# A change to a kernel

A Trainium2 kernel in raw Bass. Each change is traced through the code before it is run; then its result is given, and at the end why.

## The inputs

From the reference program:

~~~python
D_MODEL = 1024
BATCH = 1
SEQ = 256
DEPTH = 2
N_MIXERS = 4
D_FF = 2816
NORM_EPS = 1e-6
ROPE_THETA = 500000.0
ROPE_FRACTION = 4
BLOCK = 128
NEG_INF = -1e30
SWA_HEADS = 16
SWA_KV_HEADS = 2
SWA_HEAD_DIM = 64
SWA_WINDOW = 128
GDN_HEADS = 8
GDN_HEAD_DIM = 128
GDN_CONV = 4
GDN_CHUNK = 64
SSD_D_INNER = 2 * D_MODEL
SSD_HEAD_DIM = 64
SSD_HEADS = SSD_D_INNER // SSD_HEAD_DIM
SSD_GROUPS = 4
SSD_STATE = 128
SSD_CONV = 4
SSD_CHUNK = 128
DIL_PATTERN = ((128, 1), (512, 4), (2048, 16))
DIL_HEADS = 16
DIL_KV_HEADS = 4
DIL_HEAD_DIM = 64
kernel_name = "hybrid_interleaved_swa_gdn_ssd_dilated"
~~~

The reference program's inputs, by name, type and shape:

~~~text
x: float32 [1, 256, 1024]
positions: int32 [1, 256]
l0_norms: float32 [6, 1024]
l0_ffn_w_in: float32 [2, 1024, 5632]
l0_ffn_w_out: float32 [2, 2816, 1024]
a_w_in: float32 [1024, 1280]
a_b_in: float32 [1280]
a_sinks: float32 [16]
a_w_out: float32 [1024, 1024]
l1_norms: float32 [6, 1024]
l1_ffn_w_in: float32 [2, 1024, 5632]
l1_ffn_w_out: float32 [2, 2816, 1024]
b_w_in: float32 [1024, 4112]
b_conv_w: float32 [4, 3072]
b_A_log: float32 [8]
b_dt_bias: float32 [8]
b_norm: float32 [128]
b_w_out: float32 [1024, 1024]
l2_norms: float32 [6, 1024]
l2_ffn_w_in: float32 [2, 1024, 5632]
l2_ffn_w_out: float32 [2, 2816, 1024]
c_w_in: float32 [1024, 5152]
c_conv_w: float32 [4, 3072]
c_conv_b: float32 [3072]
c_dt_bias: float32 [32]
c_A_log: float32 [32]
c_D: float32 [32]
c_norm: float32 [2048]
c_w_out: float32 [2048, 1024]
l3_norms: float32 [6, 1024]
l3_ffn_w_in: float32 [2, 1024, 5632]
l3_ffn_w_out: float32 [2, 2816, 1024]
d_w_in: float32 [1024, 4608]
d_w_out: float32 [1024, 1024]
~~~

## The kernel

This version passes the check below. Parts that the changes do not touch are left out, as marked.

~~~python
from contextlib import ExitStack
import numpy as np
import concourse.bass as bass
from concourse import mybir
F32 = mybir.dt.float32
F32R = mybir.dt.float32r
I32 = mybir.dt.int32
ALU = mybir.AluOpType
ACT = mybir.ActivationFunctionType
AX = mybir.AxisListType
P = 128
D = 1024
KT = D // P
TT = 2
S = TT * P
DFF = 2816
EPS = 1e-6
FC = 256
STEPS = DFF // FC
SLOTS = 3
UNIT = 2048
NH, KVH, DH = 16, 2, 64
GQ = NH // KVH
QC, QKVC = NH * DH, (NH + 2 * KVH) * DH
ROT = DH // 4
HALF = ROT // 2
NEG = -1e30
GH, GD = 8, 128
HG = 4
NG = GH // HG
TAPS = 4
CT = 3 * GH
LEVELS = 7
STAGES = ["ffn", "swa", "ffn", "ffn", "gdn", "ffn"]
UNITS = {"ffn": 3 * STEPS, "swa": 9, "gdn": 21}
INPUTS = {"ffn": 1, "swa": 2, "gdn": 2}
UBASE = [sum(UNITS[s] for s in STAGES[:n]) for n in range(len(STAGES) + 1)]
TBASE = [sum(INPUTS[s] for s in STAGES[:n]) for n in range(len(STAGES) + 1)]
OUT_INPUTS = [TBASE[n] + 1 for n, s in enumerate(STAGES) if s != "ffn"]
FFN_OF = {n: i for i, n in enumerate(n for n, s in enumerate(STAGES) if s == "ffn")}
COEF = [0.5, 1.0, 0.5, 0.5, 1.0, 0.5]
CHUNKS = {1: (1024, "k"), 2: (1536, "k"), 3: (0, "q"), 4: (512, "q"), 5: (2048, "v"), 6: (2560, "v"),
          7: (3072, "z"), 8: (3584, "z")}
PROJ_UNITS = 17
TWO_PI = 2 * np.pi
PI_BELOW = 3.1415925
def build(nc, x, positions, l0_norms, l0_ffn_w_in, l0_ffn_w_out, a_w_in, a_b_in, a_sinks, a_w_out,
# ... lines 48 to 51 left out
    with ExitStack() as ctx:
        def sb(name, shape, dt=F32):
            return ctx.enter_context(nc.sbuf_tensor(name, shape, dt))
        def sem(name):
            return ctx.enter_context(nc.semaphore(name))
# ... lines 57 to 64 left out
        xg = sb("x_gained", [P, TT, D])
# ... lines 66 to 68 left out
        ident = sb("ident", [P, P])
# ... lines 70 to 91 left out
        small = sb("gdn_small", [P, 20, TT, GH])
        PS = ctx.enter_context(nc.psum_tensor("banks", [P, 8, 512], F32))
        def view(at, *shape):
            n = int(np.prod(shape))
            v = arena[:, at:at + n]
            if len(shape) == 2:
                v = v.rearrange("p (a b) -> p a b", a=shape[0])
            if len(shape) == 3:
                v = v.rearrange("p (a b c) -> p a b c", a=shape[0], b=shape[1])
            return v
# ... lines 102 to 109 left out
        pr = view(6400, 3, 384)
# ... lines 111 to 117 left out
        vb = view(2048, TT, D)
        khat = view(4096, TT, D)
# ... lines 120 to 124 left out
        zs = view(12288, TT, D)
# ... lines 126 to 128 left out
        NM = view(15360, 2, 512)
        rT = view(16384, 4, S)
        R1 = view(16384, 2, 512)
        vn1v = [view(8192 + 512 * hg, 512) for hg in range(NG)]
        a1v = [view(9216 + 512 * hg, 512) for hg in range(NG)]
        kbTv = view(10240, TT, D)
        ov = [khat[:, 0, :], vb[:, 0, :]]
        lasth, lastl = xh[:, KT - 2:KT, :], xl[:, KT - 2:KT, :]
        baT = cacc[0:2 * GH, 0, :]
        gpair = {kind: view(11264, D) for kind in ("ffn", "swa")}
        gpair["gdn"] = vb[:, 1, :]
# ... lines 140 to 145 left out
        w_hi, w_lo, w_used = sem("w_hi"), sem("w_lo"), sem("w_used")
        ident_built, tables = sem("ident_built"), sem("tables_built")
        xg_ready, xT_ps, xT_hi, xT_lo = sem("xg_ready"), sem("xT_psum"), sem("xT_hi"), sem("xT_lo")
# ... lines 149 to 156 left out
        sp_ready, qkv_ready, rope_ready = sem("swa_proj"), sem("qkv_ready"), sem("rope_ready")
        sT_ps, sT_done = sem("qkT_psum"), sem("qkT_done")
# ... lines 159 to 172 left out
        qss_done, rq_done, v_done, z_done, zn_done, kd_done = (
            sem("q_sumsq"), sem("q_scale"), sem("v_beta"), sem("z_silu"), sem("z_normed"), sem("k_decayed"))
# ... lines 175 to 177 left out
        y_ps, y_cp, wt_ps, wt_done = sem("y_psum"), sem("y_copied"), sem("wt_psum"), sem("wt_updated")
        c3 = {k: sem("c3_" + k) for k in ("vn0p", "vn0", "o0p", "o0", "s1p", "s1", "zp", "r1", "ap", "a1",
                                         "vn1p", "vn1", "bp", "o1")}
        osq, oss_done, ro_done = sem("o_squared"), sem("o_sumsq"), sem("o_scale")
        def own(eng, s):
            n = [0]
            def link(ins, wait=True):
                n[0] += 1
                ins.then_inc(s, 1)
                if wait:
                    eng.wait_ge(s, n[0])
                return n[0]
            return link
        def tile_done(eng, t, first, n, used):
            if t == 0:
                eng.wait_ge(first, n)
            else:
                eng.wait_ge(w_used, used)
        def order(ti, m):
            return (m % 2, m // 2) if ti in OUT_INPUTS else (m // 2, m % 2)
        def bc(ap, n):
            return ap.unsqueeze(2).to_broadcast([P, ap.shape[1], n])
        def rows(ap, n):
            return ap.unsqueeze(1).to_broadcast([P, n, ap.shape[1]])
        def heads(ap, n=HG):
            return ap.rearrange("p (h d) -> p h d", h=n)
# ... lines 204 to 206 left out
            def slot(u, c, halves):
                if not (isinstance(u, int) and u < SLOTS):
                    sp.wait_ge(w_lo, u - SLOTS + 1)
                for dst, src in halves(raw[:, c % SLOTS, :]):
                    sp.dma_start(dst, src).then_inc(raw_in[c % SLOTS], 16)
            def up(w, j, k0):
                v = w.rearrange("(k p) (s n) -> p k s n", p=P, s=2)
                at = bass.ds(j * FC, FC)
                return lambda r: [(r.rearrange("p (k s n) -> p k s n", k=4, s=2)[:, :, s, :], v[:, k0:k0 + 4, s, at])
                                  for s in range(2)]
            def down(w, r0):
                return lambda r: [(r[:, k * D:(k + 1) * D], w[bass.ds(r0 + k * P, P), :]) for k in range(2)]
            def block(w, k0, nk, c0, nc_):
                v = w.rearrange("(k p) n -> p k n", p=P)
                h = nk // 2
                return lambda r: [(r[:, q * h * nc_:(q + 1) * h * nc_].rearrange("p (k n) -> p k n", k=h),
                                   v[:, k0 + q * h:k0 + (q + 1) * h, c0:c0 + nc_]) for q in range(2)]
            def ffn(base, wi, wo):
                slot(base, 0, up(wi, 0, 0))
                slot(base + 1, 1, up(wi, 0, 4))
                with sp.Fori(1, STEPS) as j:
                    slot(base + j * 3 - 1, 2, up(wi, j, 0))
                    slot(base + j * 3, 0, up(wi, j, 4))
                    slot(base + j * 3 + 1, 1, down(wo, j * FC - FC))
                slot(base + 3 * STEPS - 1, 2, down(wo, (STEPS - 1) * FC))
# ... lines 232 to 254 left out
        def _(pool):
            link = own(pool, pool_own)
            def gain_load(g):
                src = (l0_norms if g < 6 else l1_norms)[g % 6]
                pool.dma_start(gain[:, g % 2, :], src.partition_broadcast(P)).then_inc(gain_in[g % 2], 16)
            def select(v, op, fill, base, pattern, mult):
                link(pool.affine_select(out=v, in_=v, compare_op=op, fill=fill, base=base, pattern=pattern,
                                        channel_multiplier=mult))
            gain_load(0)
            gain_load(1)
            pool.memset(mhalf[:], -0.5)
            pool.memset(ones[:], 1.0)
            link(pool.memset(ident[:], 0.0))
# ... lines 268 to 286 left out
            for i in range(HALF):
                last = pool.memset(es[:, 0, i:i + 1], float(freq[i]))
            last.then_inc(tables, 1)
            def power(out, src, scale, shift, n, final=None):
                v = pwv[:, 0:n]
                link(pool.tensor_scalar(v, src, scale, shift, ALU.mult, ALU.add))
                ins = pool.tensor_tensor(out if final is None else v, v, mhalf[:, 0:n], ALU.pow)
                if final is not None:
                    link(ins)
                    ins = pool.tensor_scalar(out, v, final, None, ALU.mult)
                return ins
            def rope_group(t, c0, nh):
                v = qkv[:, t, c0:c0 + nh * DH].rearrange("p (h d) -> p h d", h=nh)
                x1, x2 = v[:, :, 0:HALF], v[:, :, HALF:ROT]
                tm = [rope[:, i, 0:nh * HALF].rearrange("p (h d) -> p h d", h=nh) for i in range(4)]
                c, s = rows(cs[:, t, :], nh), rows(sn[:, t, :], nh)
                pool.tensor_tensor(tm[0], x1, c, ALU.mult)
                pool.tensor_tensor(tm[1], x2, s, ALU.mult)
                pool.tensor_tensor(tm[2], x2, c, ALU.mult)
                link(pool.tensor_tensor(tm[3], x1, s, ALU.mult))
                pool.tensor_tensor(x1, tm[0], tm[1], ALU.subtract)
                return pool.tensor_tensor(x2, tm[2], tm[3], ALU.add)
# ... lines 309 to 332 left out
            def fl(i):
                return small[:, i, :, :].rearrange("p t h -> p (t h)")
            def gdn():
# ... lines 336 to 352 left out
                def decays():
                    pool.wait_ge(gc_done, 2)
                    pool.tensor_tensor(sm[10], sm[10], sm[9], ALU.subtract).then_inc(gdl, 1)
                    pool.wait_ge(gdl, 1)
                    pool.tensor_scalar(sm[13], sm[9], -1.0, None, ALU.mult).then_inc(gdl, 1)
# ... lines 358 to 384 left out
                for t in range(TT):
                    pool.tensor_tensor(heads(zs[:, t, :], GH), heads(zs[:, t, :], GH), rows(nrm[:], GH),
                                       ALU.mult).then_inc(zn_done, 1)
                pool.wait_ge(kT_ps, 8)
                pool.wait_ge(ekd_done, 1)
                pool.tensor_tensor(heads(khat[:, 1, :], GH), heads(khat[:, 0, :], GH),
                                   bc(small[:, 10, 0, :], GD), ALU.mult).then_inc(kd_done, 1)
                for q in range(4 * LEVELS):
                    level, b = divmod(q, 4)
# ... lines 394 to 400 left out
                        pool.wait_ge(y_ps, q - 5)
                    pool.tensor_tensor(heads(NM[:, q % 2, :]), heads(Nm[:, b, :]), rows(lvl[:, level, :], HG),
                                       ALU.mult).then_inc(nm_ready, 1)
                for t in range(TT):
                    pool.wait_ge(oss_done, t + 1)
                    power(small[:, 19, t, :], small[:, 18, t, :], 1.0 / GD, EPS, GH).then_inc(ro_done, 1)
                    pool.wait_ge(ro_done, t + 1)
            def base_of_next(n, kind):
                if kind == "gdn":
                    pool.wait_ge(c3["r1"], NG)
                pool.wait_ge(gain_in[0], 16 * (n + 2))
                pool.wait_ge(gain_in[1], 16 * (n + 1))
                pool.tensor_tensor(gpair[kind], gain[:, 0, :], gain[:, 1, :], ALU.mult).then_inc(base_ready, 1)
                pool.wait_ge(xT_ps, 4 * TBASE[n + 1])
                for t in range(TT):
                    pool.tensor_tensor(xg[:, t, :], xs[:, t, :], gain[:, 0, :], ALU.mult).then_inc(base_ready, 1)
            for n, kind in enumerate(stages):
                pool.wait_ge(xsq, TT * (n + 1))
                power(rstd[:], xss[:], 1.0 / D, EPS, TT).then_inc(rstd_ready, 1)
                pool.wait_ge(rstd_ready, n + 1)
                if n:
# ... lines 422 to 445 left out
        def _(act):
# ... lines 447 to 456 left out
            def hi(u, c, n=UNIT):
                if isinstance(u, int) and u >= total:
                    return
                third = (u - c % 3) // 3 if isinstance(u, int) else None
                act.wait_ge(raw_in[c % 3], 32 * (third + 1))
                if u >= SLOTS:
                    act.wait_ge(w_used, u - SLOTS + 1)
                act.activation(whi[:, c % 3, 0:n], raw[:, c % 3, 0:n], ACT.Copy).then_inc(w_hi, 1)
            def hi_loop(base, j, c):
                act.wait_ge(raw_in[c % 3], j * 32 + 32 * (base // 3 + c // 3 + 1))
                act.wait_ge(w_used, j * 3 + (base + c - SLOTS + 1))
                act.activation(whi[:, c % 3, :], raw[:, c % 3, :], ACT.Copy).then_inc(w_hi, 1)
            def turned(ti, m):
                t, h = order(ti, m)
                act.wait_ge(xT_ps, 4 * ti + m + 1)
                act.activation(xh[:, 4 * h:4 * h + 4, t * P:(t + 1) * P], heads(PS[:, 6 + h, :]),
                               ACT.Copy).then_inc(xT_hi, 1)
            def square_y(n, t):
                tile_done(act, t, y_ready, n + 1, UBASE[n + 1])
                act.wait_ge(xsq, TT * n + t + 1)
                act.activation(junk[:, t, :].rearrange("p (a b) -> p a b", a=2), PS[:, 2 * t:2 * t + 2, :],
                               ACT.Square, accum_out=yss[:, t:t + 1]).then_inc(ysq, 1)
# ... lines 479 to 506 left out
                def silu(j):
                    for t in range(TT):
                        if t == 0:
                            act.wait_ge(h_ready, j + (STEPS * f + 1))
                        elif isinstance(j, int):
                            act.wait_ge(w_used, base + (3 * j + 1 if j else 2))
                        else:
                            act.wait_ge(w_used, j * 3 + (base + 1))
                        act.activation(sg[:, t, :], PS[:, 4 + t, 0:FC], ACT.Silu,
                                       scale=rstd[:, t:t + 1]).then_inc(silu_done, 1)
                def turn(j, high=hTh[:, :, :]):
                    act.wait_ge(hT_ps, j + (STEPS * f + 1))
                    act.activation(high.rearrange("p k s -> p (k s)"), PS[:, 6, :], ACT.Copy).then_inc(hT_hi, 1)
# ... lines 520 to 540 left out
            def swa(n):
# ... lines 542 to 546 left out
                def turn(e):
                    act.wait_ge(sT_ps, e + 1)
                    if e == 0:
                        act.activation(kT.rearrange("p k s -> p (k s)"), PS[:, 6, :], ACT.Copy).then_inc(sT_done, 1)
                    else:
                        act.activation(qT[:, 2 * e - 2:2 * e, :].rearrange("p k s -> p (k s)"),
                                       PS[:, 6 + e % 2, :], ACT.Copy).then_inc(sT_done, 1)
                def sink_exp(kv):
                    act.wait_ge(snk_in, kv + 1)
                    v = es[:, :, kv * GQ:(kv + 1) * GQ]
                    act.activation(v, v, ACT.Exp).then_inc(es_done, 1)
# ... lines 558 to 560 left out
                for h in range(NH):
                    if h == 4:
                        hi(base + 7, 7)
                    if h == GQ + 1:
                        sink_exp(0)
                    if h == 2:
                        turn(3)
                        turn(4)
                    act.wait_ge(s_masked, 2 * h + 2)
# ... lines 570 to 581 left out
            def gdn(n):
                base = UBASE[n]
                def f(i):
                    return small[:, i, :, :]
# ... lines 586 to 656 left out
                for b in range(4):
                    act.wait_ge(t0_ps, b + 1)
                    act.activation(Tm[:, 4 * b:4 * b + 4, :], heads(PS[:, 6 + b % 2, :]), ACT.Copy).then_inc(t0_done, 1)
                for q in range(4 * (LEVELS - 1)):
                    act.wait_ge(y_ps, q + 1)
                    if q >= 2:
                        act.wait_ge(wt_ps, q - 1)
                    act.activation(Dm[:, q % 2, :], PS[:, q % 2, :], ACT.Copy).then_inc(y_cp, 1)
                for hg in range(NG):
                    act.wait_ge(c3["vn0p"], hg + 1)
                    act.activation(Dm[:, hg, :], PS[:, hg, :], ACT.Copy).then_inc(c3["vn0"], 1)
                for hg in range(NG):
                    act.wait_ge(c3["s1p"], hg + 1)
                    act.activation(NM[:, hg, :], PS[:, 4 + hg, :], ACT.Copy).then_inc(c3["s1"], 1)
                for hg in range(NG):
                    act.wait_ge(c3["vn1p"], hg + 1)
                    act.activation(vn1v[hg], PS[:, 2 + hg, :], ACT.Copy).then_inc(c3["vn1"], 1)
                for t in range(TT):
                    act.wait_ge(c3["o0"] if t == 0 else c3["o1"], NG)
                    act.activation(kbTv[:, t, :], ov[t], ACT.Square).then_inc(osq, 1)
                for m in range(4):
                    turned(TBASE[n] + 1, m)
                for c in range(20, 22):
# ... lines 680 to 686 left out
        def _(pe):
            def mm3(dst, sh, sl, wh, wl, start, stop):
                pe.matmul(dst, sh, wh, start=start, stop=False)
                pe.matmul(dst, sh, wl, start=False, stop=False)
                return pe.matmul(dst, sl, wh, start=False, stop=stop)
            def turn_x(ti, m):
                t, h = order(ti, m)
                pe.wait_ge(xg_ready, 4 * ti + m + 1)
                if t:
                    pe.wait_ge(xT_lo, 4 * ti + (m if ti in OUT_INPUTS else m - 1))
                for k in range(4):
                    last = pe.transpose(PS[:, 6 + h, k * P:(k + 1) * P],
                                        xg[:, t, (4 * h + k) * P:(4 * h + k + 1) * P], ident[:])
                last.then_inc(xT_ps, 1)
            def wide(c, t, bank, ncol, nk, k0, start, stop, ks=None):
                wh = whi[:, c % 3, 0:nk * ncol].rearrange("p (k n) -> p k n", k=nk)
                wl = wlo[:, c % 3, 0:nk * ncol].rearrange("p (k n) -> p k n", k=nk)
                for k in ks or range(nk):
                    tok = slice(t * P, (t + 1) * P)
                    last = mm3(bank, xh[:, k0 + k, tok], xl[:, k0 + k, tok], wh[:, k, :], wl[:, k, :],
                               start and k == 0, stop and k == nk - 1)
                return last
# ... lines 709 to 721 left out
            def begin(n):
                ti = TBASE[n]
                if n == 0:
                    turn_x(ti, 0)
                turn_x(ti, 1)
                pe.wait_ge(w_lo, UBASE[n] + 1)
                pe.wait_ge(xT_lo, 4 * ti + 1)
            def turn_next(n):
                if n + 1 < len(stages):
                    turn_x(TBASE[n + 1], 0)
            def ffn(n):
                f, base, ti = FFN_OF[n], UBASE[n], TBASE[n]
                def up(c, t, k0):
                    return wide(c, t, PS[:, 4 + t, :], 512, 4, k0, k0 == 0, k0 == 4)
                def turn(j):
                    pe.wait_ge(g_done, j * 2 + (2 * STEPS * f + 2))
                    for k in range(2):
                        for t in range(TT):
                            last = pe.transpose(PS[:, 6, k * S + t * P:k * S + (t + 1) * P],
                                                gated[:, t, k * P:(k + 1) * P], ident[:])
                    last.then_inc(hT_ps, 1)
                def up_step(j):
                    pe.wait_ge(w_lo, j * 3 + base)
                    for t in range(TT):
                        pe.wait_ge(g_done, j * 2 + (2 * STEPS * f + t - 1))
                        last = up(2, t, 0)
                    last.then_inc(w_used, 1)
                    turn(j - 1)
                    pe.wait_ge(w_lo, j * 3 + (base + 1))
                    up(0, 0, 4).then_inc(h_ready, 1)
                    up(0, 1, 4).then_inc(w_used, 1)
                def step(j, first):
                    up_step(j)
                    pe.wait_ge(w_lo, j * 3 + (base + 2))
                    pe.wait_ge(hT_lo, j + STEPS * f)
                    for t in range(TT):
                        last = down(1, t, hTh, hTl, first, False)
                    last.then_inc(w_used, 1)
                def first_tile():
                    up(0, 0, 0)
                    pe.wait_ge(w_lo, base + 2)
                    pe.wait_ge(xT_lo, 4 * ti + 2)
                    wide(1, 0, PS[:, 4, :], 512, 4, 4, False, False, (0, 1))
                    turn_x(ti, 2)
                    wide(1, 0, PS[:, 4, :], 512, 4, 4, False, True, (2, 3)).then_inc(h_ready, 1)
                    turn_x(ti, 3)
# ... lines 768 to 784 left out
                pe.wait_ge(hT_lo, STEPS * f + j + 1)
                down(2, 0, lasth, lastl, False, True).then_inc(y_ready, 1)
                down(1, 1, hTh, hTl, False, False).then_inc(w_used, 1)
                down(2, 1, lasth, lastl, False, True, (0,))
                turn_next(n)
                down(2, 1, lasth, lastl, False, True, (1,)).then_inc(w_used, 1)
            def out_proj(n, c0, turned=False):
                base, ti = UBASE[n], TBASE[n] + 1
                def part(i, t, ks=(0, 1)):
                    pe.wait_ge(xT_lo, 4 * ti + 2 * (i // 2) + t + 1)
                    return down(c0 + i, t, xh[:, 2 * i:2 * i + 2, :], xl[:, 2 * i:2 * i + 2, :], i == 0, i == 3,
                                ks)
                if not turned:
                    turn_x(ti, 0)
                    turn_x(ti, 1)
                for i in range(2):
                    pe.wait_ge(w_lo, base + c0 + i + 1)
                    part(i, 0)
                    if i == 0:
                        pe.wait_ge(xg_ready, 4 * ti + 4)
                        turn_x(ti, 2)
                    part(i, 1).then_inc(w_used, 1)
                    if i == 0:
                        turn_x(ti, 3)
                pe.wait_ge(w_lo, base + c0 + 3)
                part(2, 0)
                pe.wait_ge(w_lo, base + c0 + 4)
                part(3, 0).then_inc(y_ready, 1)
                part(2, 1).then_inc(w_used, 1)
                part(3, 1, (0,))
                turn_next(n)
                part(3, 1, (1,)).then_inc(w_used, 1)
            def swa(n):
                base, ti = UBASE[n], TBASE[n]
                vcol = QC + P
                def turn_q(e):
                    for i in range(2):
                        for t in range(TT):
                            pair = 2 * e - 2 + i
                            last = pe.transpose(PS[:, 6 + e % 2, i * S + t * P:i * S + (t + 1) * P],
                                                qkv[:, t, pair * P:(pair + 1) * P], ident[:])
                    last.then_inc(sT_ps, 1)
                def scores(h):
                    pair, po, kv = h // 2, (h % 2) * DH, h // GQ
                    pe.wait_ge(sT_done, 3 if h < GQ else 5)
                    if h >= 2:
                        pe.wait_ge(s_masked, 2 * (h - 1))
                    q, k = qT[po:po + DH, pair, :], kT[po:po + DH, kv, :]
                    pe.matmul(PS[:, h % 2, 0:P], q[:, 0:P], k[:, 0:P], start=True, stop=True)
                    pe.matmul(PS[:, h % 2, P:384], q[:, P:S], k, start=True, stop=True).then_inc(s_ready, 1)
                kvbank = [PS[:, 4 + t, 0:2 * P] for t in range(TT)]
                begin(n)
                wide(0, 0, kvbank[0], 2 * P, KT, 0, True, False, range(4))
                pe.wait_ge(xT_lo, 4 * ti + 2)
                wide(0, 0, kvbank[0], 2 * P, KT, 0, False, True, range(4, KT)).then_inc(sp_ready, 1)
                pe.wait_ge(w_lo, base + 2)
                pe.wait_ge(ys_done, n)
# ... lines 842 to 850 left out
                for c in range(2, 5):
# ... lines 852 to 858 left out
                    if c == 4:
                        pe.wait_ge(sT_done, 3)
                        pe.wait_ge(qkv_ready, 4)
                        scores(0)
                        scores(1)
                    wide(c, 1, PS[:, 2 * chunk + 1, :], 512, 4, 4 * h, h == 0, h == 1).then_inc(w_used, 1)
                    if c == 3:
                        pe.wait_ge(rope_ready, 2)
# ... lines 867 to 872 left out
                        pe.transpose(PS[:, 7, 0:TAPS * CT], cwr[0:TAPS * CT, :],
                                     ident[0:TAPS * CT, 0:TAPS * CT]).then_inc(cw_ps, 1)
                        pe.wait_ge(rope_ready, 4)
                        pe.wait_ge(cw_done, 1)
                        turn_q(1)
                        pe.wait_ge(sT_done, 1)
                        turn_q(2)
                for step in range(2, NH + 3):
                    if step == 2:
                        pe.wait_ge(rope_ready, 6)
                        pe.wait_ge(sT_done, 2)
                        turn_q(3)
                        pe.wait_ge(sT_done, 3)
                        turn_q(4)
                        pe.wait_ge(qkv_ready, 6)
                    if step < NH:
                        scores(step)
                    g = step - 2
                    if 0 <= g < NH:
                        pe.wait_ge(p_ready, g + 1)
                        if g >= 2:
                            pe.wait_ge(pT_done, g - 1)
                        for i in range(3):
                            last = pe.transpose(PS[:, 2 + g % 2, i * P:(i + 1) * P], pr[:, g % 3, i * P:(i + 1) * P],
                                                ident[:])
                        last.then_inc(pT_ps, 1)
                    g = step - 3
                    if g >= 0:
                        pe.wait_ge(pT_done, g + 1)
                        if g == 0:
                            pe.wait_ge(sT_done, 5)
                        kv = g // GQ
                        v = slice(vcol + kv * DH, vcol + (kv + 1) * DH)
# ... lines 906 to 908 left out
                        pe.matmul(PS[:, 6 + kv, at], pT[:, g % 2, 2 * P:384], qkv[:, 1, v],
                                  start=False, stop=True).then_inc(pv_done, 1)
                    if step == NH - 1:
                        pe.wait_ge(xg_ready, 4 * ti + 6)
                        turn_x(ti + 1, 0)
                    if step == NH:
                        turn_x(ti + 1, 1)
                out_proj(n, 5, True)
            def gdn(n):
                base, ti = UBASE[n], TBASE[n]
                g_flat = small[:, 8, :, :].rearrange("p t h -> p (t h)")
                def col(i):
                    return slice(i * P, (i + 1) * P)
                def four(bank, lhs, rhs, start=True):
                    for i in range(HG):
                        last = pe.matmul(PS[:, bank, col(i)], lhs(i), rhs(i), start=start, stop=True)
                    return last
                def turn_chunk(c):
                    pe.wait_ge(ch_evac, 2 * c)
                    if c > 1:
                        pe.wait_ge(conv_done, 4 * (c - 1))
                    for i in range(4):
                        for t in range(TT):
                            at = (i % 2) * S + t * P
                            last = pe.transpose(PS[:, 6 + i // 2, at:at + P], stage[:, t, col(i)], ident[:])
                        if i % 2:
                            last.then_inc(fT_ready, 1)
# ... lines 936 to 1069 left out
                for hg in range(NG):
                    four(hg, lambda i: Wm[:, 8 * hg + i, :], lambda i: vb[:, 0, (hg * HG + i) * P:(hg * HG + i + 1) * P]
                         ).then_inc(c3["vn0p"], 1)
                pe.wait_ge(kd_done, 1)
                for hg in range(NG):
                    pe.wait_ge(c3["vn0"], hg + 1)
                    four(4 + hg, lambda i: khat[:, 1, (hg * HG + i) * P:(hg * HG + i + 1) * P],
                         lambda i: Dm[:, hg, col(i)]).then_inc(c3["s1p"], 1)
                for hg in range(NG):
                    four(2 + hg, lambda i: PTm[:, 2 * hg, col(i)], lambda i: Dm[:, hg, col(i)]).then_inc(c3["o0p"], 1)
                for hg in range(NG):
                    pe.wait_ge(c3["s1"], hg + 1)
                    four(6 + hg, lambda i: kbT[:, hg * HG + i, P:S], lambda i: NM[:, hg, col(i)]).then_inc(c3["zp"], 1)
                for hg in range(NG):
                    four(hg, lambda i: gqT[:, hg * HG + i, P:S], lambda i: NM[:, hg, col(i)]).then_inc(c3["ap"], 1)
                for hg in range(NG):
                    pe.wait_ge(c3["r1"], hg + 1)
                    pe.wait_ge(c3["o0"], hg + 1)
                    four(2 + hg, lambda i: Wm[:, 8 * hg + 4 + i, :], lambda i: R1[:, hg, col(i)]
                         ).then_inc(c3["vn1p"], 1)
                for hg in range(NG):
                    pe.wait_ge(c3["vn1"], hg + 1)
                    four(4 + hg, lambda i: PTm[:, 2 * hg + 1, col(i)], lambda i: vn1v[hg][:, col(i)]
                         ).then_inc(c3["bp"], 1)
                out_proj(n, PROJ_UNITS)
            pe.wait_ge(ident_built, 1)
# ... lines 1096 to 1098 left out
        def _(dve):
            link = own(dve, dve_own)
            def lo(u, c):
                if isinstance(u, int) and u >= total:
                    return
                dve.wait_ge(w_hi, u + 1)
                dve.tensor_tensor(wlo[:, c % 3, :], raw[:, c % 3, :], whi[:, c % 3, :], ALU.subtract).then_inc(w_lo, 1)
            def turned(ti, m):
                t, h = order(ti, m)
                dve.wait_ge(xT_hi, 4 * ti + m + 1)
                at = (slice(None), slice(4 * h, 4 * h + 4), slice(t * P, (t + 1) * P))
                dve.tensor_tensor(xl[at], heads(PS[:, 6 + h, :]), xh[at], ALU.subtract).then_inc(xT_lo, 1)
            def scaled(n, t, g, out, h):
                dve.wait_ge(yrs_ready, TT * n + t + 1)
                return link(dve.scalar_tensor_tensor(out=out, in0=PS[:, 2 * t + h, :], scalar=yrs[:, t:t + 1],
                                                     in1=g[:, h * 512:h * 512 + 512], op0=ALU.mult, op1=ALU.mult),
                            wait=False)
# ... lines 1116 to 1144 left out
            def next_input(n, t):
                dve.wait_ge(base_ready, 3 * (n + 1))
                if t:
                    dve.wait_ge(xg_ready, 4 * TBASE[n + 1] + 2)
                made = [scaled(n, t, gpair[stages[n]], tmp[:, h, :], h) for h in range(2)]
                for h in range(2):
                    cols = slice(h * 512, h * 512 + 512)
                    dve.wait_ge(dve_own, made[h])
                    dve.tensor_tensor(xg[:, t, cols], tmp[:, h, :], xg[:, t, cols], ALU.add).then_inc(xg_ready, 1)
# ... lines 1154 to 1193 left out
                def mul(j):
                    for t in range(TT):
                        dve.wait_ge(silu_done, j * 2 + (2 * STEPS * f + t + 1))
                        dve.scalar_tensor_tensor(out=gated[:, t, :], in0=PS[:, 4 + t, FC:2 * FC],
                                                 scalar=rstd[:, t:t + 1], in1=sg[:, t, :],
                                                 op0=ALU.mult, op1=ALU.mult).then_inc(g_done, 1)
                def turn(j, high=hTh[:, :, :], low=hTl[:, :, :]):
                    dve.wait_ge(hT_hi, j + (STEPS * f + 1))
                    flat = "p k s -> p (k s)"
                    dve.tensor_tensor(low.rearrange(flat), PS[:, 6, :], high.rearrange(flat),
                                      ALU.subtract).then_inc(hT_lo, 1)
# ... lines 1205 to 1221 left out
            def swa(n):
                base = UBASE[n]
                scale = -DH ** -0.5
                def masked(h):
                    dve.wait_ge(s_ready, h + 1)
                    if h >= 2:
                        dve.wait_ge(p_ready, h - 1)
                    for t, cols in enumerate((slice(0, P), slice(P, 384))):
                        dve.tensor_tensor_reduce(out=sc[:, h % 2, cols], in0=PS[:, h % 2, cols],
                                                 in1=smask[:, cols], scale=scale, scalar=nsink[:, h:h + 1],
                                                 op0=ALU.add, op1=ALU.min,
                                                 accum_out=nm[:, t, h:h + 1]).then_inc(s_masked, 1)
                def normed(kv):
                    hs = slice(kv * GQ, (kv + 1) * GQ)
                    dve.wait_ge(den_done, kv + 1)
                    link(dve.reciprocal(es[:, :, hs], rl[:, :, hs]))
                    dve.wait_ge(pv_done, GQ * (kv + 1))
                    for t in range(TT):
                        dve.tensor_tensor(heads(xg[:, t, kv * 512:kv * 512 + 512], GQ),
                                          heads(PS[:, 4 + 2 * t + kv, :], GQ), bc(es[:, t, hs], DH), ALU.mult
                                          ).then_inc(xg_ready, 1)
                def rows_out(g, bank, c0, nc_, used, tiles=range(TT)):
                    for t in tiles:
                        tile_done(dve, t, sp_ready, g + 1, used)
                        dve.scalar_tensor_tensor(out=qkv[:, t, c0:c0 + nc_], in0=PS[:, bank(t), 0:nc_],
                                                 scalar=rstd[:, t:t + 1], in1=bias[:, c0:c0 + nc_],
                                                 op0=ALU.mult, op1=ALU.add).then_inc(qkv_ready, 1)
                dve.wait_ge(rstd_ready, n + 1)
                rows_out(0, lambda t: 4 + t, QC, QKVC - QC, base + 1)
                lo(base + 3, 3)
                lo(base + 4, 4)
                rows_out(1, lambda t: t, 0, 512, base + 3)
                lo(base + 5, 5)
                lo(base + 6, 6)
                dve.wait_ge(cw_ps, 1)
                dve.tensor_copy(cw[:], PS[:, 7, 0:TAPS * CT]).then_inc(cw_done, 1)
                rows_out(2, lambda t: 2 + t, 512, 512, base + 5, (0,))
                masked(0)
                masked(1)
                rows_out(2, lambda t: 2 + t, 512, 512, base + 5, (1,))
# ... lines 1262 to 1280 left out
            def gdn(n):
                base = UBASE[n]
                def f(i):
                    return small[:, i, :, :]
# ... lines 1285 to 1361 left out
                for r in range(nq):
# ... lines 1363 to 1366 left out
                        dve.tensor_tensor(v, v, heads(PS[:, 4 + r % 2, :]), ALU.subtract)
                    v = Wm[:, 4 * b:4 * b + 4, :]
                    dve.tensor_tensor(v, v, heads(PS[:, 2 + r % 2, :]), ALU.subtract).then_inc(wt_done, 1)
                dve.wait_ge(rq_done, 4)
                dve.wait_ge(eg_done, 1)
                for hg in range(NG):
                    hs, cols = slice(hg * HG, hg * HG + HG), slice(hg * 512, hg * 512 + 512)
                    dve.wait_ge(c3["o0p"], hg + 1)
                    dve.tensor_tensor(heads(khat[:, 0, cols]), heads(PS[:, 2 + hg, :]), bc(small[:, 17, 0, hs], GD),
                                      ALU.mult).then_inc(c3["o0"], 1)
                for hg in range(NG):
                    hs, cols = slice(hg * HG, hg * HG + HG), slice(hg * 512, hg * 512 + 512)
                    dve.wait_ge(c3["zp"], hg + 1)
                    link(dve.tensor_tensor(heads(R1[:, hg, :]), heads(PS[:, 6 + hg, :]), bc(small[:, 11, 1, hs], GD),
                                           ALU.mult))
                    dve.tensor_tensor(R1[:, hg, :], vb[:, 1, cols], R1[:, hg, :], ALU.subtract
                                      ).then_inc(c3["r1"], 1)
                for hg in range(NG):
                    hs = slice(hg * HG, hg * HG + HG)
                    dve.wait_ge(c3["ap"], hg + 1)
                    dve.tensor_tensor(heads(a1v[hg]), heads(PS[:, hg, :]), bc(small[:, 11, 1, hs], GD),
                                      ALU.mult).then_inc(c3["a1"], 1)
                for hg in range(NG):
                    hs, cols = slice(hg * HG, hg * HG + HG), slice(hg * 512, hg * 512 + 512)
                    dve.wait_ge(c3["bp"], hg + 1)
                    dve.wait_ge(c3["a1"], hg + 1)
                    link(dve.tensor_tensor(a1v[hg], PS[:, 4 + hg, :], a1v[hg], ALU.add))
                    dve.tensor_tensor(heads(vb[:, 0, cols]), heads(a1v[hg]), bc(small[:, 17, 1, hs], GD),
                                      ALU.mult).then_inc(c3["o1"], 1)
                for t in range(TT):
                    dve.wait_ge(osq, t + 1)
                    dve.tensor_reduce(small[:, 18, t, :], heads(kbTv[:, t, :], GH), AX.X, ALU.add
                                      ).then_inc(oss_done, 1)
                dve.wait_ge(zn_done, TT)
                for hg in range(NG):
                    hs, cols = slice(hg * HG, hg * HG + HG), slice(hg * 512, hg * 512 + 512)
                    for t in range(TT):
                        dve.wait_ge(ro_done, t + 1)
                        link(dve.tensor_tensor(heads(ov[t][:, cols]), heads(ov[t][:, cols]),
                                               bc(small[:, 19, t, hs], GD), ALU.mult))
                        dve.tensor_tensor(xg[:, t, cols], ov[t][:, cols], zs[:, t, cols], ALU.mult
                                          ).then_inc(xg_ready, 1)
                for m in range(4):
                    turned(TBASE[n] + 1, m)
                for c in range(20, 22):
                    lo(base + c, c)
            for n, kind in enumerate(stages):
# ... lines 1414 to 1417 left out
            for t in range(TT):
# ... lines 1419 to 1421 left out
                for h in range(2):
                    cols = slice(h * 512, h * 512 + 512)
                    dve.wait_ge(dve_own, made[h])
                    dve.tensor_tensor(xs[:, t, cols], xs[:, t, cols], tmp[:, h, :], ALU.add).then_inc(x_out, 1)
_INS = ["x", "positions", "l0_norms", "l0_ffn_w_in", "l0_ffn_w_out", "a_w_in", "a_b_in", "a_sinks", "a_w_out",
        "l1_norms", "l1_ffn_w_in", "l1_ffn_w_out", "b_w_in", "b_conv_w", "b_A_log", "b_dt_bias", "b_norm", "b_w_out"]
def kernel(**inputs):
# ... lines 1429 to 1434 left out
    for name in _INS:
        a = _np.ascontiguousarray(inputs[name])
        arrays[f"in_{name}"] = a
        args.append(nc.dram_tensor(f"in_{name}", a.shape, _mybir.dt.from_np(a.dtype), kind="ExternalInput").ap())
    o = nc.dram_tensor("out_0", (1, S, D), F32, kind="ExternalOutput").ap()
# ... lines 1440 to 1443 left out
~~~

## The check

Each version is built for the chip and then run in the instruction-level simulator with its race detector on. The run must end, and the outputs must be finite and agree with the reference within bounds. A version can fail by a data race, a semaphore race, a deadlock, NaN or inf, wrong values, a read of memory that it has not written, or a refusal by the build. The simulator fills memory that was never written with NaN and refuses most reads of bytes that still belong to an earlier tile. The race detector takes semaphore waits and drains, with what follows from them, as order. Queue order serves between TensorE's matmuls and transposes, except in the row-tile case below; on another engine it does not order a compute instruction's write after an earlier compute instruction's read, whatever the distance. It also counts as data races, when nothing orders them, two engines on one PSUM bank and 32-partition quadrant, reads included; two matmuls from different row tiles of one tiling mode into one bank and quadrant; and two Pool instructions in which different Q7 cores both read or both write the same 16 partitions, the cores being counted from each operand's start partition. A wait on an engine's compute instruction covers its earlier compute instructions. Most reads of SBUF or PSUM bytes last written under another tensor's name are refused, padding included.

## Change 1, to the kernel above

~~~diff
--- before.py
+++ after.py
@@ -25,6 +25,7 @@
 ROT = DH // 4
 HALF = ROT // 2
 NEG = -1e30
+QBANK = [6, 4, 7, 5, 6]
 GH, GD = 8, 128
 HG = 4
 NG = GH // HG
@@ -131,8 +132,8 @@
         R1 = view(16384, 2, 512)
         vn1v = [view(8192 + 512 * hg, 512) for hg in range(NG)]
         a1v = [view(9216 + 512 * hg, 512) for hg in range(NG)]
-        kbTv = view(10240, TT, D)
         ov = [khat[:, 0, :], vb[:, 0, :]]
+        osqv = [khat[:, 1, :], view(11264, D)]
         lasth, lastl = xh[:, KT - 2:KT, :], xl[:, KT - 2:KT, :]
         baT = cacc[0:2 * GH, 0, :]
         gpair = {kind: view(11264, D) for kind in ("ffn", "swa")}
@@ -178,6 +179,7 @@
         y_ps, y_cp, wt_ps, wt_done = sem("y_psum"), sem("y_copied"), sem("wt_psum"), sem("wt_updated")
         c3 = {k: sem("c3_" + k) for k in ("vn0p", "vn0", "o0p", "o0", "s1p", "s1", "zp", "r1", "ap", "a1",
                                          "vn1p", "vn1", "bp", "o1")}
+        gated1 = sem("o_gated1")
         osq, oss_done, ro_done = sem("o_squared"), sem("o_sumsq"), sem("o_scale")
         def own(eng, s):
             n = [0]
@@ -261,7 +263,6 @@
                 link(pool.affine_select(out=v, in_=v, compare_op=op, fill=fill, base=base, pattern=pattern,
                                         channel_multiplier=mult))
             gain_load(0)
-            gain_load(1)
             pool.memset(mhalf[:], -0.5)
             pool.memset(ones[:], 1.0)
             link(pool.memset(ident[:], 0.0))
@@ -287,6 +288,7 @@
             for i in range(HALF):
                 last = pool.memset(es[:, 0, i:i + 1], float(freq[i]))
             last.then_inc(tables, 1)
+            gain_load(1)
             def power(out, src, scale, shift, n, final=None):
                 v = pwv[:, 0:n]
                 link(pool.tensor_scalar(v, src, scale, shift, ALU.mult, ALU.add))
@@ -401,10 +403,15 @@
                         pool.wait_ge(y_ps, q - 5)
                     pool.tensor_tensor(heads(NM[:, q % 2, :]), heads(Nm[:, b, :]), rows(lvl[:, level, :], HG),
                                        ALU.mult).then_inc(nm_ready, 1)
-                for t in range(TT):
-                    pool.wait_ge(oss_done, t + 1)
-                    power(small[:, 19, t, :], small[:, 18, t, :], 1.0 / GD, EPS, GH).then_inc(ro_done, 1)
-                    pool.wait_ge(ro_done, t + 1)
+                link(pool.tensor_tensor(sm[14], sm[17], sm[17], ALU.mult))
+                for m in range(2 * NG):
+                    t, hg = divmod(m, NG)
+                    hs = slice(hg * HG, hg * HG + HG)
+                    pool.wait_ge(oss_done, m + 1)
+                    r = small[:, 19, t, hs]
+                    link(pool.tensor_tensor(r, small[:, 18, t, hs], small[:, 14, t, hs], ALU.mult))
+                    link(power(r, r, 1.0 / GD, EPS, HG))
+                    pool.tensor_tensor(r, r, small[:, 17, t, hs], ALU.mult).then_inc(ro_done, 1)
             def base_of_next(n, kind):
                 if kind == "gdn":
                     pool.wait_ge(c3["r1"], NG)
@@ -550,7 +557,7 @@
                         act.activation(kT.rearrange("p k s -> p (k s)"), PS[:, 6, :], ACT.Copy).then_inc(sT_done, 1)
                     else:
                         act.activation(qT[:, 2 * e - 2:2 * e, :].rearrange("p k s -> p (k s)"),
-                                       PS[:, 6 + e % 2, :], ACT.Copy).then_inc(sT_done, 1)
+                                       PS[:, QBANK[e], :], ACT.Copy).then_inc(sT_done, 1)
                 def sink_exp(kv):
                     act.wait_ge(snk_in, kv + 1)
                     v = es[:, :, kv * GQ:(kv + 1) * GQ]
@@ -563,7 +570,7 @@
                         hi(base + 7, 7)
                     if h == GQ + 1:
                         sink_exp(0)
-                    if h == 2:
+                    if h == 3:
                         turn(3)
                         turn(4)
                     act.wait_ge(s_masked, 2 * h + 2)
@@ -669,11 +676,15 @@
                     act.wait_ge(c3["s1p"], hg + 1)
                     act.activation(NM[:, hg, :], PS[:, 4 + hg, :], ACT.Copy).then_inc(c3["s1"], 1)
                 for hg in range(NG):
+                    act.wait_ge(c3["o0p"], hg + 1)
+                    act.activation(osqv[0][:, hg * 512:hg * 512 + 512], PS[:, 2 + hg, :], ACT.Square
+                                   ).then_inc(osq, 1)
+                for hg in range(NG):
                     act.wait_ge(c3["vn1p"], hg + 1)
                     act.activation(vn1v[hg], PS[:, 2 + hg, :], ACT.Copy).then_inc(c3["vn1"], 1)
-                for t in range(TT):
-                    act.wait_ge(c3["o0"] if t == 0 else c3["o1"], NG)
-                    act.activation(kbTv[:, t, :], ov[t], ACT.Square).then_inc(osq, 1)
+                for hg in range(NG):
+                    act.wait_ge(c3["o1"], hg + 1)
+                    act.activation(osqv[1][:, hg * 512:hg * 512 + 512], a1v[hg], ACT.Square).then_inc(osq, 1)
                 for m in range(4):
                     turned(TBASE[n] + 1, m)
                 for c in range(20, 22):
@@ -796,16 +807,16 @@
                                 ks)
                 if not turned:
                     turn_x(ti, 0)
-                    turn_x(ti, 1)
                 for i in range(2):
                     pe.wait_ge(w_lo, base + c0 + i + 1)
                     part(i, 0)
-                    if i == 0:
-                        pe.wait_ge(xg_ready, 4 * ti + 4)
-                        turn_x(ti, 2)
-                    part(i, 1).then_inc(w_used, 1)
-                    if i == 0:
-                        turn_x(ti, 3)
+                if not turned:
+                    turn_x(ti, 1)
+                pe.wait_ge(xg_ready, 4 * ti + 4)
+                turn_x(ti, 2)
+                part(0, 1).then_inc(w_used, 1)
+                turn_x(ti, 3)
+                part(1, 1).then_inc(w_used, 1)
                 pe.wait_ge(w_lo, base + c0 + 3)
                 part(2, 0)
                 pe.wait_ge(w_lo, base + c0 + 4)
@@ -821,12 +832,12 @@
                     for i in range(2):
                         for t in range(TT):
                             pair = 2 * e - 2 + i
-                            last = pe.transpose(PS[:, 6 + e % 2, i * S + t * P:i * S + (t + 1) * P],
+                            last = pe.transpose(PS[:, QBANK[e], i * S + t * P:i * S + (t + 1) * P],
                                                 qkv[:, t, pair * P:(pair + 1) * P], ident[:])
                     last.then_inc(sT_ps, 1)
                 def scores(h):
                     pair, po, kv = h // 2, (h % 2) * DH, h // GQ
-                    pe.wait_ge(sT_done, 3 if h < GQ else 5)
+                    pe.wait_ge(sT_done, (2 if h < 4 else 3) if h < GQ else 5)
                     if h >= 2:
                         pe.wait_ge(s_masked, 2 * (h - 1))
                     q, k = qT[po:po + DH, pair, :], kT[po:po + DH, kv, :]
@@ -873,18 +884,17 @@
                         pe.transpose(PS[:, 7, 0:TAPS * CT], cwr[0:TAPS * CT, :],
                                      ident[0:TAPS * CT, 0:TAPS * CT]).then_inc(cw_ps, 1)
                         pe.wait_ge(rope_ready, 4)
+                        pe.wait_ge(qkv_ready, 2)
+                        turn_q(1)
                         pe.wait_ge(cw_done, 1)
-                        turn_q(1)
-                        pe.wait_ge(sT_done, 1)
                         turn_q(2)
                 for step in range(2, NH + 3):
                     if step == 2:
+                        pe.wait_ge(qkv_ready, 6)
+                    if step == 3:
                         pe.wait_ge(rope_ready, 6)
-                        pe.wait_ge(sT_done, 2)
                         turn_q(3)
-                        pe.wait_ge(sT_done, 3)
                         turn_q(4)
-                        pe.wait_ge(qkv_ready, 6)
                     if step < NH:
                         scores(step)
                     g = step - 2
@@ -893,8 +903,8 @@
                         if g >= 2:
                             pe.wait_ge(pT_done, g - 1)
                         for i in range(3):
-                            last = pe.transpose(PS[:, 2 + g % 2, i * P:(i + 1) * P], pr[:, g % 3, i * P:(i + 1) * P],
-                                                ident[:])
+                            last = pe.matmul(PS[:, 2 + g % 2, i * P:(i + 1) * P], pr[:, g % 3, i * P:(i + 1) * P],
+                                             ident[:], start=True, stop=True)
                         last.then_inc(pT_ps, 1)
                     g = step - 3
                     if g >= 0:
@@ -1252,9 +1262,9 @@
                 lo(base + 4, 4)
                 rows_out(1, lambda t: t, 0, 512, base + 3)
                 lo(base + 5, 5)
-                lo(base + 6, 6)
                 dve.wait_ge(cw_ps, 1)
                 dve.tensor_copy(cw[:], PS[:, 7, 0:TAPS * CT]).then_inc(cw_done, 1)
+                lo(base + 6, 6)
                 rows_out(2, lambda t: 2 + t, 512, 512, base + 5, (0,))
                 masked(0)
                 masked(1)
@@ -1367,47 +1377,58 @@
                         dve.tensor_tensor(v, v, heads(PS[:, 4 + r % 2, :]), ALU.subtract)
                     v = Wm[:, 4 * b:4 * b + 4, :]
                     dve.tensor_tensor(v, v, heads(PS[:, 2 + r % 2, :]), ALU.subtract).then_inc(wt_done, 1)
-                dve.wait_ge(rq_done, 4)
                 dve.wait_ge(eg_done, 1)
-                for hg in range(NG):
-                    hs, cols = slice(hg * HG, hg * HG + HG), slice(hg * 512, hg * 512 + 512)
+                dve.wait_ge(zn_done, TT)
+                def part_of(hg):
+                    return slice(hg * HG, hg * HG + HG), slice(hg * 512, hg * 512 + 512)
+                def sumsq(t, hg):
+                    hs, cols = part_of(hg)
+                    dve.wait_ge(osq, 2 * t + hg + 1)
+                    dve.tensor_reduce(small[:, 18, t, hs], heads(osqv[t][:, cols]), AX.X, ALU.add).then_inc(oss_done, 1)
+                def output(t, hg):
+                    hs, cols = part_of(hg)
+                    dve.wait_ge(ro_done, 2 * t + hg + 1)
+                    dve.tensor_tensor(heads(xg[:, t, cols]), heads(ov[t][:, cols]), bc(small[:, 19, t, hs], GD),
+                                      ALU.mult).then_inc(xg_ready, 1)
+                for hg in range(NG):
+                    hs, cols = part_of(hg)
                     dve.wait_ge(c3["o0p"], hg + 1)
-                    dve.tensor_tensor(heads(khat[:, 0, cols]), heads(PS[:, 2 + hg, :]), bc(small[:, 17, 0, hs], GD),
-                                      ALU.mult).then_inc(c3["o0"], 1)
-                for hg in range(NG):
-                    hs, cols = slice(hg * HG, hg * HG + HG), slice(hg * 512, hg * 512 + 512)
+                    dve.wait_ge(osq, hg + 1)
+                    dve.tensor_tensor(khat[:, 0, cols], PS[:, 2 + hg, :], zs[:, 0, cols], ALU.mult
+                                      ).then_inc(c3["o0"], 1)
+                for hg in range(NG):
+                    hs, cols = part_of(hg)
                     dve.wait_ge(c3["zp"], hg + 1)
                     link(dve.tensor_tensor(heads(R1[:, hg, :]), heads(PS[:, 6 + hg, :]), bc(small[:, 11, 1, hs], GD),
                                            ALU.mult))
                     dve.tensor_tensor(R1[:, hg, :], vb[:, 1, cols], R1[:, hg, :], ALU.subtract
                                       ).then_inc(c3["r1"], 1)
                 for hg in range(NG):
-                    hs = slice(hg * HG, hg * HG + HG)
+                    sumsq(0, hg)
+                for hg in range(NG):
+                    hs, cols = part_of(hg)
                     dve.wait_ge(c3["ap"], hg + 1)
                     dve.tensor_tensor(heads(a1v[hg]), heads(PS[:, hg, :]), bc(small[:, 11, 1, hs], GD),
                                       ALU.mult).then_inc(c3["a1"], 1)
-                for hg in range(NG):
-                    hs, cols = slice(hg * HG, hg * HG + HG), slice(hg * 512, hg * 512 + 512)
+                output(0, 0)
+                for hg in range(NG):
                     dve.wait_ge(c3["bp"], hg + 1)
                     dve.wait_ge(c3["a1"], hg + 1)
-                    link(dve.tensor_tensor(a1v[hg], PS[:, 4 + hg, :], a1v[hg], ALU.add))
-                    dve.tensor_tensor(heads(vb[:, 0, cols]), heads(a1v[hg]), bc(small[:, 17, 1, hs], GD),
-                                      ALU.mult).then_inc(c3["o1"], 1)
-                for t in range(TT):
-                    dve.wait_ge(osq, t + 1)
-                    dve.tensor_reduce(small[:, 18, t, :], heads(kbTv[:, t, :], GH), AX.X, ALU.add
-                                      ).then_inc(oss_done, 1)
-                dve.wait_ge(zn_done, TT)
-                for hg in range(NG):
-                    hs, cols = slice(hg * HG, hg * HG + HG), slice(hg * 512, hg * 512 + 512)
-                    for t in range(TT):
-                        dve.wait_ge(ro_done, t + 1)
-                        link(dve.tensor_tensor(heads(ov[t][:, cols]), heads(ov[t][:, cols]),
-                                               bc(small[:, 19, t, hs], GD), ALU.mult))
-                        dve.tensor_tensor(xg[:, t, cols], ov[t][:, cols], zs[:, t, cols], ALU.mult
-                                          ).then_inc(xg_ready, 1)
-                for m in range(4):
-                    turned(TBASE[n] + 1, m)
+                    dve.tensor_tensor(a1v[hg], PS[:, 4 + hg, :], a1v[hg], ALU.add).then_inc(c3["o1"], 1)
+                for hg in range(NG):
+                    hs, cols = part_of(hg)
+                    sumsq(1, hg)
+                    dve.wait_ge(c3["o1"], hg + 1)
+                    dve.tensor_tensor(vb[:, 0, cols], a1v[hg], zs[:, 1, cols], ALU.mult).then_inc(gated1, 1)
+                    if hg == 0:
+                        turned(TBASE[n] + 1, 0)
+                dve.wait_ge(gated1, NG)
+                output(1, 0)
+                output(0, 1)
+                turned(TBASE[n] + 1, 1)
+                output(1, 1)
+                turned(TBASE[n] + 1, 2)
+                turned(TBASE[n] + 1, 3)
                 for c in range(20, 22):
                     lo(base + c, c)
             for n, kind in enumerate(stages):
~~~

### Trace

1. Hunks in order:
- `QBANK`: q turns 1 to 4 go to banks 4, 7, 5, 6.
- `kbTv` is dropped; `osqv` = `khat[:, 1, :]` and arena 11264..12288.
- New semaphore `gated1`.
- `gain_load(1)` moves behind the table memsets.
- Pool norm loop: four trips, slots 14, 17, 18, 19 of `small`; `ro_done` reaches 4.
- ACT `turn` reads `QBANK[e]`; turns 3 and 4 move to h == 3.
- ACT squares banks 2 and 3, then `a1v`; `osq` reaches 4.
- `out_proj` is reordered.
- `turn_q` banks and waits, and the `scores` wait, change; turns 3 and 4 move to step 3.
- The probability transpose becomes a matmul with `ident`.
- The DVE `cw` copy moves before `lo(base + 6)`.
- The DVE gdn tail is rewritten; the `rq_done` wait is removed.

2. Are the q-turn banks free when PE writes them?
- Bank 4 (`turn_q(1)`): last reader is `rows_out(0, ...)`, `qkv_ready` 1; PE waits for 2.
- Bank 7 (`turn_q(2)`): last reader is the `cw` copy; `pe.wait_ge(cw_done, 1)` stands directly before.
- Bank 5 (`turn_q(3)`): last reader gave `qkv_ready` 2, already waited for.
- Bank 6 (`turn_q(4)`): last reader is ACT `turn(0)`, `sT_done` 1; the c == 4 wait `pe.wait_ge(sT_done, 3)` is kept.

The projections use banks 0 to 3. PV writes banks 4 to 7 only after `pe.wait_ge(sT_done, 5)` at g == 0. The three removed `sT_done` waits guarded banks that are no longer reused that way.

3. Can the later turns hang? Step 2 on PE: `qkv_ready` 6, `scores(2)` (`s_masked` 2), then bank 2 after `p_ready` 1. ACT h = 2 needs `s_masked` 6, so `masked(2)`, which needs `s_ready` 3 and `p_ready` 1. Step 3 on PE issues turns 3 and 4 before any wait on `sT_done` 5; ACT at h = 3 copies them and PV g = 0 proceeds. Heads 0 to 3 read qT pairs 0 and 1 (`sT_done` 2), heads 4 to 7 pairs 2 and 3 (3), heads 8 to 15 need 5. The rest of the ACT head loop and the `pT` copies are left out. The printed waits form no cycle.

4. The `cw` copy now waits only on `cw_ps` (c == 3) after `lo(base + 5)`, which needs `w_used` base+3 from c == 2. For the copy a dependency is shed and none is added; `lo(base + 6)` now stands behind the `cw_ps` wait. `gain_load(1)` keeps its count, and the printed consumer waits on `gain_in[1]`.

5. `pe.matmul(bank, pr, ident, start=True, stop=True)` gives `pr.T @ I`, the same transpose, 128 columns wide, SBUF operands into PSUM. Three starts land in one bank. The Trainium skill, "PSUM — Partial Sum Buffer", states that a first matmul clears the written-bits and leaves the data, so blocks 0 and 1 survive, and nothing accumulates there. The `p_ready` and `pT_done` waits are unchanged.

6. `out_proj`, ti = output input, m → (t, h) = (0,0), (1,0), (0,1), (1,1).
- `part(0,0)` and `part(1,0)` read `xh[0:4]` of tile 0 after `xT_lo` 4ti+1.
- `turn_x(ti,1)` rewrites bank 6 after `xT_lo` 4ti+1.
- `turn_x(ti,2)` writes bank 7 after `xg_ready` 4ti+4, which in swa follows the `normed(1)` read of bank 7.
- `part(0,1)` waits `xT_lo` 4ti+2; `turn_x(ti,3)` waits 4ti+3.

`w_used` still rises four times in unit order. Unit c0+1 is needed before the first rise; its `hi` needs only `w_used` base+c0−1, given earlier. In gdn `part(0,0)` (t = 0) writes the tile's output banks, read as 2t and 2t+1 by `square_y`; `down` is left out. DVE `turned(0)` follows the `a1` reads of banks 0 and 1 and so covers them. Banks 2 and 3 were released by the `vn1` waits.

7. Do ACT and DVE meet on banks 2 and 3? ACT squares bank 2+hg after `o0p`; DVE reads it after `dve.wait_ge(osq, hg + 1)`. PE rewrites it for `vn1p` after `o0` hg+1, which follows both readers. While DVE reads bank 2, ACT may read bank 3, a different bank.

8. Are the `osqv` targets free? `khat[:, 1, :]` was read by the `s1p` matmuls; ACT has waited `s1p` 2 in the loop before. Arena 11264..12288 is the range the old `kbTv[:, 1, :]` wrote; the write follows `o1`, hence `bp`, hence the earlier `zp` matmuls. The gdn `gpair` is `vb[:, 1, :]`, elsewhere. `sumsq` reads each half after `osq` 1, 2, 3, 4, all raised by ACT in that order.

9. DVE against itself.
- `output(0, hg)` reads `khat[:, 0]` written by the `o0` ops; the `link` on the R1 product waits on a later DVE instruction and covers them.
- The in-place add waits `a1`.
- The `vb[:, 0]` product waits `o1` hg+1; its earlier PE reader `vn0p` precedes `bp`.
- `output(1, hg)` follows `dve.wait_ge(gated1, NG)`.
- `zs` is read after `zn_done` 2, a wait that also covers earlier Pool work, so it replaces `rq_done` for the Pool instructions issued before it.

10. Pool loop. m = 0..3 is (0,0), (0,1), (1,0), (1,1), the order in which `sumsq` raises `oss_done`. Each trip links the product, the `pwv` write and the power, so `pwv` is reused only after a wait. `output` waits 2t+hg+1: 1, 3, 2, 4. It raises `xg_ready` as (0,0), (1,0), (0,1), (1,1), which matches step 6. All operands start at partition 0 in SBUF. The writer of slot 17 and earlier users of slot 14 are left out. The square comes after the 28 `nm_ready` trips and their `y_ps` waits.

11. Values. Old: o = rq·O, r = (Σo²/128 + eps)^−0.5, result o·r·z. New: slot 18 = ΣO², times rq², the same power, times rq, applied to O·z. Tile 1 uses O = `a1v` after the add. The two forms agree.

12. Hang in the tail? DVE `o0` needs `osq` 1 and 2, which need `s1p` and `o0p`, none behind DVE. `output(0,0)` needs `ro_done` 1, from `sumsq(0,0)` earlier on DVE. `turned(0)` needs ACT past `osq` 4 (`o1` 2 is already raised) and `turn_x(ti,0)`, which needs `output(0,0)` and follows `bp`. `output(1,0)` needs `oss_done` 3, raised before it. `turned(1)` to `turned(3)` follow the outputs their PE turns wait for. Every wait is met by an earlier instruction.

13. Weighing. Each printed bank reuse, count and alias closes on a wait. The riskiest new access is the shared read of banks 2 and 3 by ACT and DVE, closed by `dve.wait_ge(osq, hg + 1)`; next is `turn_q(4)` into bank 6, closed by `pe.wait_ge(sT_done, 3)` at c == 4. What remains open is slot 14 and the unprinted part of the swa head loop. The forecast is that this version passes.

Verdict before the run: it passes the check (chance of passing: 75 in 100).

### Result

The version passed the check.

## Why change 1 passed

A near version failed with a data race:

~~~text
PsumBankConflict: PSUM bank conflict (core 0): Activation READ(banks) and the earlier DVE READ(banks) both use PSUM bank 2, partitions 0-31, and nothing orders them: the earlier instruction is DVE instruction #566 and engine Activation is only synchronized with DVE instructions through #565.
Prior Instruction I-6113 : DVE TensorTensor wait:S[c3_o0p]>=1 out=[dt.float32@mixer_arena_set+4096:[[17408, 128], [1, 512]]] in=[dt.float32@banks_set+1024:[[4096, 128], [1, 512]], dt.float32@mixer_arena_set+12288:[[17408, 128], [1, 512]]] op=AluOpType.mult  update:S[c3_o0]++1
[cut]
~~~

From that version to this one:

~~~diff
--- before.py
+++ after.py
@@ -904,6 +904,6 @@
                             pe.wait_ge(pT_done, g - 1)
                         for i in range(3):
-                            last = pe.transpose(PS[:, 2 + g % 2, i * P:(i + 1) * P], pr[:, g % 3, i * P:(i + 1) * P],
-                                                ident[:])
+                            last = pe.matmul(PS[:, 2 + g % 2, i * P:(i + 1) * P], pr[:, g % 3, i * P:(i + 1) * P],
+                                             ident[:], start=True, stop=True)
                         last.then_inc(pT_ps, 1)
                     g = step - 3
@@ -1096,5 +1096,4 @@
                     pe.wait_ge(c3["r1"], hg + 1)
                     pe.wait_ge(c3["o0"], hg + 1)
-                    pe.wait_ge(osq, hg + 1)
                     four(2 + hg, lambda i: Wm[:, 8 * hg + 4 + i, :], lambda i: R1[:, hg, col(i)]
                          ).then_inc(c3["vn1p"], 1)
@@ -1395,4 +1394,5 @@
                     hs, cols = part_of(hg)
                     dve.wait_ge(c3["o0p"], hg + 1)
+                    dve.wait_ge(osq, hg + 1)
                     dve.tensor_tensor(khat[:, 0, cols], PS[:, 2 + hg, :], zs[:, 0, cols], ALU.mult
                                       ).then_inc(c3["o0"], 1)
~~~

The change gives banks 2 and 3 a second reader. After the `o0p` matmuls, ACT squares `PS[:, 2 + hg, :]` into `osqv[0]` and DVE multiplies the same bank by `zs[:, 0, cols]` into `khat[:, 0, cols]`. Both wait on `c3["o0p"]`, which orders each after PE but not one after the other. The check counts two engines on one bank and quadrant as a race, reads included. The Trainium skill, "PSUM — Partial Sum Buffer", states the same of the chip: a ScalarE read beside a VectorE read raises a collision error and mostly returns wrong data.

The line that keeps it right is `dve.wait_ge(osq, hg + 1)`. ACT raises `osq` to 1 and 2 on its squares of banks 2 and 3, so DVE reads each bank only after ACT has left it.

The near version had this wait on PE only, as `pe.wait_ge(osq, hg + 1)`. That guards the `vn1p` rewrite and leaves the two readers unordered. Its message names I-6113, the DVE multiply that waits on `c3_o0p`, writes arena offset 4096 (`khat[:, 0]`) and raises `c3_o0`, against an Activation read of bank 2. That read is the new Square, because the later `vn1` copy of the bank follows `vn1p`, which PE raises only after `c3["o0"]`. With the wait on DVE, PE's `pe.wait_ge(c3["o0"], hg + 1)` covers both readers, so the PE wait can go. The remaining hunk, the transpose turned into a matmul, lies in `swa` and orders neither read. A chip run is not run.

The trace in hindsight. Step 7 decided it: it found the shared ACT and DVE read of banks 2 and 3 and closed it with `dve.wait_ge(osq, hg + 1)`, the line the near version lacked. One sentence of step 2 is false as written: the projections do not all use banks 0 to 3, since the k/v projection writes `kvbank`, banks 4 and 5. The step's conclusion stands, because `pe.wait_ge(qkv_ready, 2)` follows both reads of those banks. Steps 3, 6, 9 and 10 rested partly on left-out lines: the swa head loop and `pT` copies, the banks of `down`, the place of `rq_done` on Pool, and the writer of slot 17 and earlier users of slot 14. For the q projections the claim of banks 0 to 3 matches the banks that `rows_out(1, ...)` and `rows_out(2, ...)` read; `chunk` on the PE side is unprinted. The pass settles these doubts in the simulator.

To carry over. When a change adds a second engine reading a PSUM bank and 32-partition quadrant that another engine already reads, check that semaphore waits or drains, or what follows from them, order one reader after the other's completion; a shared wait on the producing matmul alone, or a wait placed only before the next write, leaves the two reads unordered.
